# One hybrid transformer layer: SSD and attention branches, then feed-forward

A Trainium2 kernel in Tile, and a series of changes to it. Each change is traced through the code, then its result is given.

For most of its projections the kernel splits each fp32 operand into an F32R high and low part and multiplies with the three matmuls of `mm3`. Most weights stream through `load_next` and `next_w` into the `whi` and `wlo` ring, as a rule one tile ahead of use. An SSD loop and an attention loop over 16 heads interleave with projection jobs popped from `fill`, and a feed-forward stage in two halves ends the layer. The sums of squares taken by `row_sums` are deferred in `later` and issued on TensorE by `flush`. Tile assigns slots from pools such as `gp`, `wp` and `zp` and orders the engines by the dependences it traces.

## The inputs

The reference program's inputs, by name, type and shape:

~~~text
x: float32 [1, 512, 1024]
c: float32 [1, 1024]
norm1_w: float32 [1, 1024]
norm2_w: float32 [1, 1024]
w_ada: float32 [1, 1024, 6144]
b_ada: float32 [1, 6144]
w_in: float32 [1, 1024, 6160]
conv_w: float32 [1, 4, 2048]
conv_b: float32 [1, 2048]
dt_bias: float32 [1, 16]
a_log: float32 [1, 16]
d_skip: float32 [1, 16]
ssd_norm_w: float32 [1, 1024]
q_norm_w: float32 [1, 64]
k_norm_w: float32 [1, 64]
attn_norm_w: float32 [1, 1024]
w_out: float32 [1, 2048, 1024]
w_ff1: float32 [1, 1024, 4096]
w_ff2: float32 [1, 4096, 1024]
~~~

## The kernel

This version passes the check below.

~~~python
import itertools
import math
from contextlib import ExitStack
import concourse.bass as bass
import concourse.tile as tile
from concourse import mybir
from concourse.masks import make_identity
from concourse._compat import with_exitstack
F32 = mybir.dt.float32
F32R = mybir.dt.float32r
I32 = mybir.dt.int32
AF = mybir.ActivationFunctionType
OP = mybir.AluOpType
DEP = mybir.DependencyInfo(mybir.DependencyClass.NoSync, mybir.DependencyReason.DATA)
P = 128
T = 512
D = 1024
KT = D // P
NEG = -1.0e30
EPS = 1e-6
BLK = [512, 384, 256, 128]
OFF = [0, 512, 1024, 896]
CAUSAL = 1280
V_N1, V_N2, V_SN, V_AN, V_DS = 0, 8, 16, 24, 32
V_BA, V_CW, V_CB, V_QN, V_KN, V_DT, V_AL = 40, 88, 152, 168, 169, 170, 186
NV = 202
PSUM_BUFS = dict(d=3, s=3, o=1, m=1)
KOUT = [8, 12, 0, 1, 9, 13]
XBC_REST = [2, 3, 10, 14, 4, 5, 11, 15, 6, 7]
@with_exitstack
def tile_hybrid_layer(ctx, tc, xT, vec, c_row, ada_e, ada_r, w_a, w_dt, w_x, w_z, w_v, w_qk,
                      w_o, w_f1a, w_f1, w_f2, out):
    nc = tc.nc
    PSUM = bass.MemoryType.PSUM
    def f(ap):
        return ap.bitcast(F32)
    constp = ctx.enter_context(tc.tile_pool(name="constp", bufs=1))
    wp = ctx.enter_context(tc.tile_pool(name="wp", bufs=2))
    hp = ctx.enter_context(tc.tile_pool(name="hp", bufs=16))
    gp = ctx.enter_context(tc.tile_pool(name="gp", bufs=9))
    dramp = ctx.enter_context(tc.tile_pool(name="dramp", bufs=1, space=bass.MemoryType.DRAM))
    ps = ctx.enter_context(tc.tile_pool(name="ps", bufs=1, space=PSUM))
    def bank(tag):
        return ps.tile([P, T], F32, tag=tag, name="ps_" + tag,
                       bufs=PSUM_BUFS[tag])
    def ftile():
        return gp.tile([P, T], F32, tag="f2", name="f2")
    batch = {"set": None, "marker": None, "members": []}
    SETS = {AF.Exp: "natural_log_exp_and_others", AF.Ln: "natural_log_exp_and_others",
            AF.Silu: "silu_and_others"}
    def act(out_, in_, func, **kw):
        if batch["set"] != SETS[func]:
            m = nc.scalar.preload_act_table_set(SETS[func])
            for i in batch["members"]:
                tc.add_manual_dep(m.ins, i, DEP, reason="table set")
            batch.update(set=SETS[func], marker=m.ins.name, members=[])
        ins = nc.scalar.activation(out_, in_, func, **kw)
        tc.add_manual_dep(ins.ins, batch["marker"], DEP, reason="table set")
        batch["members"].append(ins.ins.name)
        return ins
    vecs = constp.tile([P, NV], F32, name="vecs")
    nc.sync.dma_start(vecs, vec)
    def col(base, i=0, n=P):
        return vecs[:n, base + i:base + i + 1]
    ident = constp.tile([P, P], F32, name="ident")
    make_identity(nc, ident)
    one_f = constp.tile([P, 1], F32, name="one_f")
    nc.vector.memset(one_f, 1.0)
    one_r = constp.tile([P, P], F32R, name="one_r")
    nc.vector.tensor_copy(one_r, one_f.to_broadcast([P, P]))
    def split(hi, lo, src, heng=None, leng=None):
        if heng is nc.scalar:
            a = nc.scalar.copy(hi, src)
        else:
            a = nc.vector.tensor_copy(hi, src)
        return a, (leng or nc.vector).tensor_tensor(lo, src, f(hi), op=OP.subtract)
    def split_scaled(hi, lo, src, w):
        nc.scalar.activation(hi, src, AF.Copy, scale=w)
        nc.vector.scalar_tensor_tensor(lo, src, w, f(hi), op0=OP.mult, op1=OP.subtract)
    def split_shifted(hi, lo, src, b):
        nc.scalar.activation(hi, src, AF.Identity, bias=b, scale=1.0)
        return nc.vector.scalar_tensor_tensor(lo, src, b, f(hi), op0=OP.add, op1=OP.subtract)
    def rsqrt(dst, ssq, n, rows, pool_tile):
        m, r, t = pool_tile(), pool_tile(), pool_tile()
        m, r, t = m[:rows], r[:rows], t[:rows]
        nc.vector.tensor_scalar(m, ssq, 1.0 / n, EPS, op0=OP.mult, op1=OP.add)
        act(t, m, AF.Ln)
        act(r, t, AF.Exp, scale=-0.5)
        sq = nc.scalar.activation(t, r, AF.Square)
        nc.vector.scalar_tensor_tensor(t, t, -0.5, m, op0=OP.mult, op1=OP.mult)
        dst = m if dst is None else dst
        end = nc.vector.scalar_tensor_tensor(dst, t, 1.5, r, op0=OP.add, op1=OP.mult)
        chain[:] = [sq.ins.name, end.ins.name]
        return dst
    chain = []
    def pinned(ins, pin=True):
        if pin:
            tc.keep_in_program_order(ins)
    def mm3(dst, lh, ll, rh, rl, start, stop, pin=False):
        pinned(nc.tensor.matmul(dst, lhsT=lh, rhs=rh, start=start, stop=False), pin)
        nc.tensor.matmul(dst, lhsT=lh, rhs=rl, start=False, stop=False)
        nc.tensor.matmul(dst, lhsT=ll, rhs=rh, start=False, stop=stop)
    def both_parts(p, both, rh, rl, start, stop):
        nc.tensor.matmul(p, lhsT=both, rhs=rh, start=start, stop=False)
        nc.tensor.matmul(p, lhsT=both, rhs=rl, start=False, stop=stop)
    SIX = 6 * P
    pools = {}
    def ring():
        return (wp.tile([P, D], F32R, tag="whi", name="whi", bufs=3),
                wp.tile([P, D], F32R, tag="wlo", name="wlo", bufs=3))
    def in_late():
        return [pools["late"].tile([P, D], F32R, tag="lw", name="lw", bufs=4) for _ in range(2)]
    def in_f1():
        return [pools["f1"].tile([P, T], F32R, tag="f1w", name="f1w", bufs=8) for _ in range(2)]
    def in_ff():
        return (pools["ff"].tile([P, T], F32R, tag="uh", name="f1h"),
                pools["ff"].tile([P, T], F32R, tag="ul", name="f1l"))
    plan = [(w_a[k], SIX, 1, ring) for k in range(KT)]
    plan += [(w_x[n], D, n > 1, ring) for n in range(10)] + [(w_z[n], D, 1, ring) for n in range(8)]
    for n in range(8):
        plan += [(w, D, 1, ring) for w in (w_qk[2 * n], w_qk[2 * n + 1], w_v[n])]
    plan += [(w_o[n], D, n < 9, in_late if n in (12, 13) else ring) for n in range(16)]
    plan += [(w_f1a[k], T, 1, in_f1 if k < 4 else in_ff) for k in range(KT)]
    for half in range(2):
        plan += [(w_f1[16 * half + n - 4], D, 0, ring) for n in range(0 if half else 4, 16)]
        plan += [(w_f2[16 * half + n], D, 0, ring) for n in range(16)]
    ready = []
    behind = {}
    def load_next():
        if plan:
            src, width, pool, place = plan.pop(0)
            raw = wp.tile([P, D], F32, tag="wraw", name="wraw", bufs=3)
            nc.sync.dma_start(raw[:, :width], src)
            hi, lo = place()
            ins = split(hi[:, :width], lo[:, :width], raw[:, :width], nc.scalar,
                        nc.gpsimd if pool else nc.vector)
            if width in behind:
                for i, n in zip(ins, behind[width]):
                    tc.add_manual_dep(i.ins, n, DEP, reason="order")
            ready.append((hi, lo))
    def next_w(ahead=1):
        while len(ready) <= ahead and plan:
            load_next()
        return ready.pop(0)
    def mm_tile(p, w, rh, rl, k0=0, k1=KT):
        hi, lo = w
        for k in range(k0, k0 + KT):
            s = slice((k - k0) * P, (k - k0 + 1) * P)
            mm3(p, hi[:, s], lo[:, s], rh[k], rl[k], k == 0, k == k1 - 1)
    def dense(rh, rl):
        p = bank("d")
        mm_tile(p, next_w(), rh, rl)
        return p
    def six_banks():
        return [bank(t) for t in "dddsss"]
    ALL = slice(0, T)
    HALF = (slice(0, T // 2), slice(T // 2, T))
    def mm_all(accs, k, w, rh, rl, t=ALL, opened=False):
        for n in range(len(accs)):
            mm_out(accs, n, k, w, rh, rl, t, opened)
    def mm_out(accs, n, k, w, rh, rl, t=ALL, opened=False):
        hi, lo = w
        s = slice(n * P, (n + 1) * P)
        mm3(accs[n][:, t], hi[:, s], lo[:, s], rh[k][:, t], rl[k][:, t], k == 0 and not opened,
            k == KT - 1)
    def sumsq(dst, src, first, eng=None):
        if first:
            nc.scalar.activation(dst, src, AF.Square)
        else:
            s = ftile()
            nc.scalar.activation(s, src, AF.Square)
            (eng or nc.vector).tensor_add(dst, dst, s)
    def sum_parts(acc, t=ALL):
        sh = gp.tile([P, T], F32R, tag="sh", name="sh", bufs=1)[:, t]
        sl = gp.tile([P, T], F32R, tag="sl", name="sl", bufs=1)[:, t]
        split(sh, sl, acc[:, t])
        return sh, sl
    def colsum(sh, sl, t=ALL):
        p = bank("m")[:, t]
        pinned(nc.tensor.matmul(p, lhsT=one_r, rhs=sh, start=True, stop=False))
        nc.tensor.matmul(p, lhsT=one_r, rhs=sl, start=False, stop=True)
        return p
    x8 = ctx.enter_context(tc.tile_pool(name="x8", bufs=8))
    hh, hl = [], []
    dtc = constp.tile([P, 4, 16], F32, name="dtc")
    nac = constp.tile([P, 4, 16], F32, name="nac")
    arow_d = dramp.tile([16, CAUSAL], F32, name="arow_d")
    cs_d = dramp.tile([1, D], F32, name="cs_d")
    def weigh(dst, w, c):
        return nc.vector.tensor_tensor_reduce(out=w, in0=w, in1=c, scale=1.0, scalar=0.0,
                                              op0=OP.mult, op1=OP.add, accum_out=dst)
    with tc.tile_pool(name="startp", bufs=1) as sp:
        crow, ctmp = [sp.tile([KT, P], F32, name=n) for n in ("crow", "ctmp")]
        nc.sync.dma_start(crow, c_row.rearrange("o (k p) -> (o k) p", k=KT))
        pick = sp.tile([KT, KT, P], F32, name="pick")
        nc.gpsimd.memset(pick, 1.0)
        nc.gpsimd.affine_select(pick, pick, pattern=[[-1, KT], [0, P]], base=0,
                                channel_multiplier=1, compare_op=OP.is_equal, fill=0.0)
        act(ctmp, crow, AF.Exp, scale=-1.0)
        nc.vector.tensor_scalar(ctmp, ctmp, 1.0, None, op0=OP.add)
        nc.vector.reciprocal(ctmp, ctmp)
        nc.vector.tensor_mul(crow, crow, ctmp)
        cs = sp.tile([P, D], F32, name="cs")
        def spread():
            pc = bank("s"), bank("s")
            for k in range(KT):
                nc.tensor.matmul(pc[k // 4][:, k % 4 * P:(k % 4 + 1) * P], lhsT=pick[:, k, :],
                                 rhs=crow, start=True, stop=True)
            for h in range(2):
                nc.vector.tensor_copy(cs[:, h * T:(h + 1) * T], pc[h])
        def ada_load(k):
            w = sp.tile([P, 2, D], F32, tag="wa", name="wa", bufs=3)
            for j in (1, 0):
                nc.sync.dma_start(w[:, j, :], ada_e[k, :, j, :])
            return w
        xt = []
        ssq = sp.tile([P, T], F32, name="ssq1")
        for k in range(KT):
            t = sp.tile([P, T], F32, tag="xt", name="xt", bufs=8)
            nc.sync.dma_start(t, xT[k * P:(k + 1) * P, :])
            xt.append(t)
            sumsq(ssq, t, k == 0)
            if k == 3:
                spread()
        w0 = ada_load(0)
        nc.sync.dma_start(cs_d.rearrange("o (k p) -> (o k) p", k=KT), crow)
        wdt_raw = sp.tile([P, P], F32, name="wdt_raw")
        nc.sync.dma_start(wdt_raw, w_dt)
        wdt = sp.tile([P, KT, 48], F32R, name="wdt")
        zero = sp.tile([P, KT * 48], F32, name="zero")
        nc.gpsimd.memset(zero, 0.0)
        nc.gpsimd.tensor_copy(wdt.rearrange("p k c -> p (k c)"), zero)
        wdt_k = wdt_raw.rearrange("p (k c) -> p k c", k=KT)
        r4 = sp.tile([P, 4], F32, name="r4")
        pm = bank("m")
        for j in range(4):
            nc.tensor.matmul(pm[:, j:j + 1], lhsT=ssq[:, j * P:(j + 1) * P], rhs=one_f,
                             start=True, stop=True)
        sc0 = sp.tile([P, 2], F32, tag="sc", name="sc", bufs=2)
        w_end = weigh(sc0[:, 1:2], w0[:, 1, :], cs)
        rsqrt(r4, pm[:, :4], D, P, lambda: sp.tile([P, 4], F32, tag="r4t", name="r4t", bufs=3))
        behind[SIX] = chain[:]
        load_next()
        behind.clear()
        split(wdt[:, :, :16], wdt[:, :, 32:], wdt_k)
        r1 = bank("o")
        for j in range(4):
            nc.tensor.matmul(r1[:, j * P:(j + 1) * P], rhs=ident, start=True, stop=True,
                             lhsT=r4[:, j:j + 1].to_broadcast([P, P]))
        accs = six_banks()
        dtp = bank("m")
        scaled = [chain[1]]
        def prepare(k):
            if k == 0:
                w = w0
            else:
                w = ada_load(k)
                load_next()
            sc = sc0 if k == 0 else sp.tile([P, 2], F32, tag="sc", name="sc", bufs=2)
            for j in (1, 0) if k else (0,):
                ins = weigh(sc[:, j:j + 1], w[:, j, :], cs)
                if k or j == 0:
                    tc.add_manual_dep(ins.ins, scaled[-1], DEP, reason="order")
            nc.vector.tensor_scalar(sc[:, 1:2], sc[:, 1:2], col(V_BA, 8 + k), 1.0,
                                    op0=OP.add, op1=OP.add)
            nc.vector.tensor_mul(sc[:, 1:2], sc[:, 1:2], col(V_N1, k))
            nc.vector.tensor_add(sc[:, 0:1], sc[:, 0:1], col(V_BA, k))
            xr = ftile()
            a = hp.tile([P, T], F32R, tag="h", name="hh")
            b = hp.tile([P, T], F32R, tag="h", name="hl")
            for t in (ALL,) if k else HALF:
                ins = nc.vector.scalar_tensor_tensor(xr[:, t], xt[k][:, t], sc[:, 1:2], r1[:, t],
                                                     op0=OP.mult, op1=OP.mult)
                split_shifted(a[:, t], b[:, t], xr[:, t], sc[:, 0:1])
            scaled.append(ins.ins.name)
            hh.append(a)
            hl.append(b)
        def dt_mm(k):
            both_parts(dtp[:48], wdt[:, k, :], hh[k], hl[k], k == 0, k == KT - 1)
        prepare(0)
        for k in range(KT):
            if k + 1 < KT:
                prepare(k + 1)
            if k < KT - 2:
                w = next_w()
                for t in (ALL,) if k else HALF:
                    mm_all(accs, k, w, hh, hl, t, t == HALF[1])
                dt_mm(k)
        ws = [next_w(0), next_w(0)]
        for k in (KT - 2, KT - 1):
            dt_mm(k)
        for n in range(6):
            for k in (KT - 2, KT - 1):
                mm_out(accs, n, k, ws[k - KT + 2], hh, hl)
    mask = constp.tile([P, T], F32, tag="mask", name="mask")
    selT = constp.tile([P, 4 * P], F32R, name="selT")
    rhl = constp.tile([P, T], F32R, name="rhl")
    selm = constp.tile([P, P + 6], F32R, name="selm")
    gsum = constp.tile([P, P + 3], F32R, name="gsum")
    gsel = constp.tile([P, 4], F32R, name="gsel")
    def make_masks():
        di, dj = ftile().bitcast(I32), ftile().bitcast(I32)
        wc, we = ftile(), ftile()
        nc.gpsimd.iota(di, pattern=[[-1, T]], base=T - P, channel_multiplier=1)
        nc.vector.memset(wc, 1.0)
        nc.gpsimd.affine_select(wc, wc, pattern=[[1, T]], base=2 * P - T, channel_multiplier=-1,
                                compare_op=OP.is_ge, fill=0.0)
        for m in (3, 15):
            nc.vector.tensor_scalar(dj, di, m, None, op0=OP.bitwise_and)
            nc.vector.tensor_copy(we, dj)
            nc.vector.tensor_scalar(we, we, 0.0, None, op0=OP.is_equal)
            nc.vector.tensor_add(wc, wc, we)
        nc.gpsimd.affine_select(wc, wc, pattern=[[-1, T]], base=T - P, channel_multiplier=1,
                                compare_op=OP.is_ge, fill=0.0)
        nc.vector.tensor_scalar(mask, wc, 0.0, NEG, op0=OP.is_equal, op1=OP.mult)
        for n in (2, 3):
            nc.vector.tensor_scalar(we, wc, float(n), math.log(n), op0=OP.is_equal, op1=OP.mult)
            nc.vector.tensor_add(mask, mask, we)
        sf, sg = ftile(), ftile()
        nc.vector.memset(sf, 1.0)
        nc.gpsimd.affine_select(sf[:8], sf[:8], pattern=[[-2, 4], [-1, 2], [0, 64]], base=0,
                                channel_multiplier=1, compare_op=OP.is_equal, fill=0.0)
        nc.vector.memset(sg, 0.0)
        nc.vector.memset(sg[:12, :4], 1.0)
        nc.gpsimd.affine_select(sg[:12, :4], sg[:12, :4], pattern=[[-1, 4]], base=-8,
                                channel_multiplier=1, compare_op=OP.is_equal, fill=0.0)
        nc.vector.memset(sg[:64, 22:23], 1.0)
        nc.vector.memset(sg[64:, 23:24], 1.0)
        nc.vector.memset(sg[:, 187:188], 0.25)
        nc.vector.tensor_copy(selm, sg[:, 16:P + 22])
        nc.vector.tensor_copy(gsum, sg[:, 176:P + 179])
        nc.vector.tensor_copy(rhl, sg[:, T - 1:].to_broadcast([P, T]))
        for d, r in ((selT, sf[:8]), (gsel, sg[:12, :4])):
            nc.vector.tensor_copy(d, sg[:, T - 1:].to_broadcast([P, d.shape[1]]))
            nc.vector.tensor_copy(d[:r.shape[0]], r)
            nc.vector.tensor_copy(d[32:32 + r.shape[0]], r)
    modc = constp.tile([P, 4, KT], F32, name="modc")
    adac = constp.tile([P, 4, 16], F32, name="adac")
    def ada_steps(m, cs, ws, after=None):
        def load(n):
            r, h = (8 * m + n // 2) * P, n % 2 * T
            nc.sync.dma_start(ws[n % 2], ada_r[r:r + P, h:h + T])
        load(0)
        for n in range(16):
            yield
            if n < 15:
                load(n + 1)
            ins = weigh(adac[:, m, n:n + 1], ws[n % 2], cs[n % 2])
            if after and n == 0:
                tc.add_manual_dep(ins.ins, after, DEP, reason="order")
        a = adac[:, m, :].rearrange("p (n h) -> p n h", h=2)
        nc.vector.tensor_add(modc[:, m, :], a[:, :, 0], a[:, :, 1])
        nc.vector.tensor_add(modc[:, m, :], modc[:, m, :],
                             vecs[:, V_BA + 16 + 8 * m:V_BA + 24 + 8 * m])
    def ada_tiles(tile_):
        t = [tile_() for _ in range(4)]
        for h in range(2):
            nc.sync.dma_start(t[h], cs_d[:, h * T:(h + 1) * T].to_broadcast([P, T]))
        return t[:2], t[2:]
    def ada_run(steps, n):
        for _ in range(n):
            next(steps, None)
    early = ExitStack()
    work = early.enter_context(tc.tile_pool(name="work", bufs=2))
    rawp = early.enter_context(tc.tile_pool(name="rawp", bufs=4))
    def wide(tag, dt_):
        return work.tile([P, CAUSAL], dt_, tag=tag, name="wk_" + tag)
    aneg = constp.tile([P, 16], F32, name="aneg")
    def dt_raw():
        z_ = rawp.tile([P, T], F32, tag="raw", name="z_", bufs=6)[:48]
        nc.vector.tensor_copy(z_, dtp[:48])
        return z_
    def dt_cols(z_):
        pt = bank("o")
        for j in range(4):
            nc.tensor.transpose(pt[:, j * 48:(j + 1) * 48], z_[:, j * P:(j + 1) * P],
                                ident[:48, :48])
        pj = pt[:, :192].rearrange("p (j c) -> p j c", j=4)
        rows = lambda base: vecs[:, base:base + 16].unsqueeze(1).to_broadcast([P, 4, 16])
        small = rawp.tile([P, T], F32, tag="raw", name="dt_small", bufs=6)
        z, u, s2, q = [small[:, 64 * i:64 * (i + 1)] for i in range(4)]
        act(aneg, vecs[:, V_AL:V_AL + 16], AF.Exp)
        z3 = z.rearrange("p (j h) -> p j h", j=4)
        nc.vector.tensor_add(z3, pj[:, :, :16], rows(V_DT))
        nc.vector.tensor_add(z3, z3, pj[:, :, 32:])
        nc.vector.tensor_scalar(u, z, -1.0, None, op0=OP.mult)
        nc.vector.tensor_tensor(u, u, z, op=OP.min)
        act(u, u, AF.Exp)
        def finish():
            nc.vector.tensor_scalar(q, u, 2.0, None, op0=OP.add)
            nc.vector.reciprocal(q, q)
            nc.vector.tensor_mul(u, u, q)
            nc.vector.tensor_mul(s2, u, u)
            nc.vector.tensor_scalar(q, s2, 1.0 / 17.0, None, op0=OP.mult)
            for n in (15, 13, 11, 9, 7, 5, 3):
                nc.vector.scalar_tensor_tensor(q, q, 1.0 / n, s2, op0=OP.add, op1=OP.mult)
            nc.vector.scalar_tensor_tensor(q, q, 1.0, u, op0=OP.add, op1=OP.mult)
            nc.vector.tensor_scalar(z, z, 0.0, None, op0=OP.max)
            nc.vector.scalar_tensor_tensor(dtc.rearrange("p j h -> p (j h)"), q, 2.0, z,
                                           op0=OP.mult, op1=OP.add)
            s3 = s2.rearrange("p (j h) -> p j h", j=4)
            nc.vector.scalar_tensor_tensor(s3, dtc, -1.0,
                                           aneg.unsqueeze(1).to_broadcast([P, 4, 16]),
                                           op0=OP.mult, op1=OP.mult)
            return s2
        return finish
    def dt_sums(s2):
        pt = bank("o")
        for j in range(4):
            pinned(nc.tensor.transpose(pt[:16, j * P:(j + 1) * P], s2[:, j * 16:(j + 1) * 16],
                                       ident), j == 0)
        arow = wide("A", F32)[:16]
        for j in range(4):
            nc.vector.tensor_tensor_scan(arow[:, OFF[j]:OFF[j] + BLK[j]],
                                         one_f[:16].to_broadcast([16, BLK[j]]),
                                         pt[:16, j * P:], initial=0.0, op0=OP.mult, op1=OP.add)
        nc.sync.dma_start(arow_d, arow)
        return arow
    def sum_cols(arow):
        pt = bank("o")
        for j in range(4):
            pinned(nc.tensor.transpose(pt[:, j * 16:(j + 1) * 16], arow[:, OFF[j]:OFF[j] + P],
                                       ident[:16, :16]), j == 0)
        nc.vector.tensor_scalar(nac.rearrange("p j h -> p (j h)"), pt[:, :64], -1.0, None,
                                op0=OP.mult)
    ssd = ExitStack()
    bcp = ssd.enter_context(tc.tile_pool(name="bcp", bufs=1))
    xs, cb, xdt, zt, BC = [None] * 8, {}, {}, [], {}
    def conv(p, c):
        dst = x8.tile([P, T], F32, tag="x8", name="xs") if c < 8 else ftile()
        acc = ftile()
        w = lambda i: vecs[:, V_CW + 4 * c + i:V_CW + 4 * c + i + 1]
        nc.scalar.activation(acc, p, AF.Identity, bias=col(V_CB, c), scale=w(3))
        for i in (2, 1, 0):
            d = 3 - i
            nc.vector.scalar_tensor_tensor(acc[:, d:], p[:, :T - d], w(i), acc[:, d:],
                                           op0=OP.mult, op1=OP.add)
        held, conv_held[:] = conv_held[:], [lambda: conv_end(c, dst, acc)]
        for end in held:
            end()
    conv_held = []
    def conv_end(c, dst, acc):
        tc.keep_in_program_order(act(dst, acc, AF.Silu))
        if c < 8:
            xs[c] = dst
        else:
            t = bcp.tile([P, 2 * T], F32R, tag="xd" if c % 4 == 1 else "bc", name="bc", bufs=2)
            a, b = t[:, :T], t[:, T:]
            split(a, b, dst)
            BC[c] = (a, b)
    def make_cb(g):
        bh, bl = BC[8 + g]
        ch, cl = BC[12 + g]
        t = bcp.tile([P, CAUSAL], F32, tag="cb", name="cb", bufs=3)
        p0, p13, p2 = bank("s"), bank("s"), bank("s")
        for j, p in ((0, p0), (1, p13), (3, p13[:, 384:]), (2, p2)):
            s = slice(j * P, (j + 1) * P)
            mm3(p[:, :BLK[j]], bh[:, s], bl[:, s], ch[:, j * P:], cl[:, j * P:], True, True,
                pin=j == 0)
        nc.scalar.copy(t[:, :512], p0)
        nc.scalar.copy(t[:, 512:1024], p13)
        nc.scalar.copy(t[:, 1024:], p2[:, :256])
        cb[g] = t
    def parts(t):
        return t.rearrange("p (i e s c) -> p i e s c", i=4, e=2, s=2)
    def weighted_sum(p, t, e, Wh, Wl):
        W = Wh, Wl
        for n, (j, i) in enumerate(((0, 0), (0, 1), (1, 0), (1, 1), (2, 0), (3, 0), (2, 1), (3, 1))):
            m = (2 * j + e) * P
            nc.tensor.matmul(p[:, j * P:], lhsT=t[:, m:m + P], rhs=W[i][:, OFF[j]:OFF[j] + BLK[j]],
                             start=n == 0, stop=n == 7)
    def ssd_pair(c):
        pt = bank("s")
        for i in range(4):
            s = slice(i * P, (i + 1) * P)
            nc.tensor.transpose(pt[:, s], xs[c][:, s], ident)
        d = ftile()
        t = xdt[c] = bcp.tile([P, 2 * T], F32R, tag="xd", name="xd", bufs=2)
        v = lambda ap: ap.rearrange("p (i e c) -> p i e c", i=4, e=2)
        nc.vector.tensor_mul(v(d), v(pt), dtc[:, :, 2 * c:2 * c + 2].unsqueeze(3)
                             .to_broadcast([P, 4, 2, 64]))
        split(parts(t)[:, :, :, 0, :], parts(t)[:, :, :, 1, :], v(d), nc.scalar)
    def ssd_scores(h):
        A = wide("A", F32)
        nc.sync.dma_start(A, arow_d[h:h + 1, :].to_broadcast([P, CAUSAL]))
        for d in (A[:, :1024].rearrange("p (j q) -> p j q", j=2)[:, :, :P],
                  A[:, 896:1152].rearrange("p (j q) -> p j q", j=2)):
            nc.gpsimd.affine_select(d, d, pattern=[[0, 2], [1, P]], base=0, channel_multiplier=-1,
                                    compare_op=OP.is_ge, fill=NEG)
        for j in range(4):
            s = slice(OFF[j], OFF[j] + BLK[j])
            act(A[:, s], A[:, s], AF.Exp, bias=nac[:, j, h:h + 1])
        nc.vector.tensor_mul(A, A, cb[h // 4])
        Gh, Gl = wide("H", F32R), wide("L", F32R)
        split(Gh, Gl, A, nc.scalar)
        return Gh, Gl
    def ssd_out(h, Gh, Gl):
        c, e = h // 2, h % 2
        p = bank("o")
        weighted_sum(p, xdt[c], e, Gh, Gl)
        r = slice(e * 64, e * 64 + 64)
        nc.vector.scalar_tensor_tensor(xs[c][r], xs[c][r], vecs[r, V_DS + c:V_DS + c + 1], p[:64],
                                       op0=OP.mult, op1=OP.add)
        nc.vector.tensor_add(xs[c][r], xs[c][r], p[64:])
    def gate_sum(g, b):
        acc = ftile()
        for n, c in enumerate((2 * g, 2 * g + 1)):
            nc.gpsimd.tensor_mul(xs[c], xs[c], zt[c])
            sumsq(acc, xs[c], n == 0)
        row_sums(b, acc, gsum[:, 3 - g:P + 3 - g])
    def gate_norm(g):
        p = bank("s")
        pinned(nc.tensor.matmul(p, lhsT=gsel[:, g:g + 1].to_broadcast([P, P]), rhs=rhl,
                                start=True, stop=True))
        r = ftile()
        nc.scalar.copy(r, p)
        for c in (2 * g, 2 * g + 1):
            nc.gpsimd.tensor_mul(xs[c], xs[c], r)
    def z_job(n):
        p = dense(hh, hl)
        z = zp.tile([P, T], F32, tag="z8", name="z8")
        if n < 2:
            act(z, p, AF.Silu)
        else:
            nc.scalar.copy(z, p)
        zt.append(z)
    qs = constp.tile([P, 1], F32, name="qs")
    nc.vector.tensor_scalar(qs, col(V_QN), 64.0 ** -0.5, None, op0=OP.mult)
    raws, vts, pqs, stacks, yatt = {}, {}, {}, {}, []
    later = []
    def flush():
        while later:
            later.pop(0)()
    def row_sums(b, sq, w, start=False, stop=False, src=None):
        sh = gp.tile([P, T], F32R, tag="sh", name="sh", bufs=1)
        sl = gp.tile([P, T], F32R, tag="sl", name="sl", bufs=1)
        if src is None:
            nc.scalar.copy(sh, sq)
        else:
            nc.scalar.activation(sh, src, AF.Square)
        nc.gpsimd.tensor_tensor(sl, sq, f(sh), op=OP.subtract)
        def sums():
            pinned(nc.tensor.matmul(pqs[b], lhsT=w, rhs=sh, start=start, stop=False))
            nc.tensor.matmul(pqs[b], lhsT=w, rhs=sl, start=False, stop=stop)
        later.append(sums)
    def qk_job(b, i):
        p = dense(hh, hl)
        flush()
        if i == 0:
            pqs[b] = bank("m")
        t = rawp.tile([P, T], F32, tag="raw", name="raw", bufs=6)
        nc.scalar.copy(t, p)
        sq = ftile()
        nc.scalar.activation(sq, p, AF.Square)
        row_sums(b, sq, selm[:, 6 - 2 * i:P + 6 - 2 * i], i == 0, i == 3, src=p)
        raws[b, i] = t
    def v_job(pair):
        p = dense(hh, hl)
        flush()
        t = rawp.tile([P, T], F32, tag="vt", name="vt")
        nc.scalar.copy(t, p)
        vts[pair] = t
    def qk_rows(b):
        flush()
        r = rsqrt(None, pqs[b][:12], 64, 12, ftile)
        split(rhl[:12], rhl[32:44], r)
    def qk_scale(pair):
        b = pair // 2
        for i in (2 * (pair % 2), 2 * (pair % 2) + 1):
            pr = bank("s")
            w = selT[:, i * P:(i + 1) * P]
            pinned(nc.tensor.matmul(pr, lhsT=w, rhs=rhl, start=True, stop=True))
            t = raws[b, i]
            nc.vector.scalar_tensor_tensor(t, t, col(V_KN) if i % 2 else qs, pr,
                                           op0=OP.mult, op1=OP.mult)
    def qk_stack(pair):
        b, i = pair // 2, 2 * (pair % 2)
        q, k = raws[b, i], raws[b, i + 1]
        QA, QB, KA, KB = [qp.tile([P, T], F32R, tag=f"st{e}", name="st") for e in range(4)]
        ql = qp.tile([P, T], F32R, tag="ql", name="ql")
        qh, kh, kl = [qp.tile([P, T], F32R, tag=t, name=t, bufs=1) for t in ("qh", "kh", "kl")]
        split(qh, ql, q, nc.scalar)
        for d, s in ((QA[:64], qh[:64]), (QA[64:], qh[:64]), (QB[:64], qh[64:]), (QB[64:], qh[64:])):
            nc.scalar.dma_start(f(d), f(s))
        split(kh, kl, k, nc.scalar)
        for d, s in ((KA[:64], kh[:64]), (KB[64:], kh[64:]), (KA[64:], kl[:64]), (KB[:64], kl[64:])):
            nc.sync.dma_start(f(d), f(s))
        stacks[pair] = (QA, QB, ql, KA, KB)
    vhl = {}
    def v_pair(pair):
        pt = bank("s")
        for i in range(4):
            s = slice(i * P, (i + 1) * P)
            nc.tensor.transpose(pt[:, s], vts[pair][:, s], ident)
        t = vhl[pair] = qp.tile([P, 2 * T], F32R, tag="vhl", name="vhl")
        for e in range(2):
            split(parts(t)[:, :, e, 0, :], parts(t)[:, :, e, 1, :],
                  pt.rearrange("p (i e c) -> p i e c", i=4, e=2)[:, :, e, :], nc.scalar)
    QOFF = [896, 1024, 512, 0]
    def scores(h):
        pair, e = h // 2, h % 2
        QA, QB, ql, KA, KB = stacks[pair]
        Qs, Ks = (QA, KA) if e == 0 else (QB, KB)
        r = slice(e * 64, e * 64 + 64)
        A = wide("A", F32)
        p3, p20, p1 = bank("s"), bank("s"), bank("s")
        qt = ((3, p3), (2, p20), (0, p20[:, 384:]), (1, p1))
        for i, lo in ((0, 0), (1, 0), (0, 1), (1, 1), (2, 0), (3, 0), (2, 1), (3, 1)):
            i, p = qt[i]
            s, n = slice(i * P, (i + 1) * P), (i + 1) * P
            if lo:
                nc.tensor.matmul(p[:, :n], lhsT=ql[r, s], rhs=Ks[r, :n], start=False, stop=True)
            else:
                nc.tensor.matmul(p[:, :n], lhsT=Qs[:, s], rhs=Ks[:, :n], start=True, stop=False)
        st = qp.tile([P, 16], F32, tag="stat", name="stat", bufs=4)
        for i, p in qt:
            n = (i + 1) * P
            nc.vector.tensor_tensor_reduce(out=A[:, QOFF[i]:QOFF[i] + n], in0=p[:, :n],
                                           in1=mask[:, T - n:], scale=1.0, scalar=NEG,
                                           op0=OP.add, op1=OP.max, accum_out=st[:, i:i + 1])
        nc.vector.tensor_scalar(st[:, 4:8], st[:, 0:4], -1.0, None, op0=OP.mult)
        for i, _ in qt:
            a = A[:, QOFF[i]:QOFF[i] + (i + 1) * P]
            act(a, a, AF.Exp, bias=st[:, 4 + i:5 + i], accum_out=st[:, 8 + i:9 + i])
        nc.vector.reciprocal(st[:, 12:16], st[:, 8:12])
        return A, st
    def norm(h, A, st):
        for i in (3, 2, 0, 1):
            a = A[:, QOFF[i]:QOFF[i] + (i + 1) * P]
            nc.scalar.activation(a, a, AF.Copy, scale=st[:, 12 + i:13 + i])
    def flip(h, A, st):
        Ph, Pl = wide("H", F32R), wide("L", F32R)
        p0, p13, p2 = bank("s"), bank("s"), bank("s")
        for j, p in ((0, p0), (1, p13), (3, p13[:, 384:]), (2, p2)):
            for i in range(j, 4):
                nc.tensor.transpose(p[:, (i - j) * P:(i - j + 1) * P],
                                    A[:, QOFF[i] + j * P:QOFF[i] + (j + 1) * P], ident)
        for p, a, n in ((p0, 0, 512), (p13, 512, 512), (p2, 1024, 256)):
            split(Ph[:, a:a + n], Pl[:, a:a + n], p[:, :n], nc.scalar)
        return Ph, Pl
    def attend(h, Ph, Pl):
        pair, e = h // 2, h % 2
        if e == 0:
            yatt.append(zp.tile([P, T], F32, tag="z8", name="ya"))
        p = bank("o")
        weighted_sum(p, vhl[pair], e, Ph, Pl)
        r = slice(e * 64, e * 64 + 64)
        y = yatt[pair]
        nc.scalar.copy(y[r], p[:64])
        nc.vector.tensor_add(y[r], y[r], p[64:])
        if e == 1:
            sumsq(ssq_a, y, pair == 0, nc.gpsimd if h < 15 else nc.vector)
    x1 = [None] * 8
    def out_add(n, p):
        t = x8.tile([P, T], F32, tag="x8", name="x1")
        nc.sync.dma_start(t, xT[n * P:(n + 1) * P, :])
        x1[n] = t
        nc.vector.scalar_tensor_tensor(x1[n], p, modc[:, 0, n:n + 1], x1[n],
                                       op0=OP.mult, op1=OP.add)
    adap = tc.tile_pool(name="adap", bufs=1, side="right")
    adapool = adap.__enter__()
    steps = ada_steps(0, *ada_tiles(lambda: adapool.tile([P, T], F32, tag="ada", name="ada",
                                                         bufs=4)))
    finish = dt_cols(dt_raw())
    conv(accs[0], KOUT[0])
    conv(accs[1], KOUT[1])
    for n, c in enumerate(XBC_REST):
        p = dense(hh, hl)
        if n in (2, 4, 6):
            make_cb(n // 2 - 1)
        conv(p, c)
        if n < 2:
            for i in (2 * n + 2, 2 * n + 3):
                conv(accs[i], KOUT[i])
        if n >= 4:
            ada_run(steps, 2)
        if n == 4:
            arow = dt_sums(finish())
        if n == 8:
            sum_cols(arow)
            make_masks()
    conv_held.pop()()
    ada_run(steps, 99)
    adap.__exit__(None, None, None)
    zctx = ExitStack()
    zp = zctx.enter_context(tc.tile_pool(name="zp", bufs=8, side="right"))
    for n in range(2):
        z_job(n)
    fill = [lambda n=n: z_job(n) for n in range(2, 8)]
    def pair_jobs(p):
        b, i = p // 2, 2 * (p % 2)
        def last():
            v_job(p)
            if i:
                qk_rows(b)
        return [lambda: qk_job(b, i), lambda: qk_job(b, i + 1), last]
    def run_fill(n):
        for _ in range(n):
            if fill:
                fill.pop(0)()
    for p in range(3):
        fill += pair_jobs(p)
    GATE_SUM, GATE_NORM = (8, 9, 14, 18), (12, 12, 19, 24)
    def gates(i):
        for g in range(4):
            if GATE_SUM[g] == i:
                gate_sum(g, max(g - 1, 0))
        for g in range(4):
            if GATE_NORM[g] == i:
                gate_norm(g)
    pend = None
    ssd_pair(0)
    for h in range(16):
        g = ssd_scores(h)
        if pend:
            ssd_out(*pend)
        if h % 2 and h < 15:
            ssd_pair(h // 2 + 1)
        pend = (h, *g)
        if h == 6:
            make_cb(3)
        run_fill(1)
        if h == 7:
            for z in zt[2:]:
                act(z, z, AF.Silu)
        gates(h)
        if h == 14:
            qk_scale(0)
    ssd_out(*pend)
    run_fill(99)
    ssd.close()
    att = ExitStack()
    qp = att.enter_context(tc.tile_pool(name="qp", bufs=2))
    ssq_a = qp.tile([P, T], F32, name="ssq_a", bufs=1)
    yh, yl = [], []
    def y_split():
        for c in range(8):
            a = hp.tile([P, T], F32R, tag="h", name="yh")
            b = hp.tile([P, T], F32R, tag="h", name="yl")
            split_scaled(a, b, xs[c], col(V_SN, c))
            yh.append(a)
            yl.append(b)
    for p in range(3, 8):
        fill += pair_jobs(p)
    fill.append(y_split)
    fill += [lambda n=n: out_add(n, dense(yh, yl)) for n in range(8)]
    ah, al = [None] * 8, [None] * 8
    def ya_split(c, pool, tag, bufs):
        a = pool.tile([P, T], F32R, tag=tag, name="ah", bufs=bufs)
        b = pool.tile([P, T], F32R, tag=tag, name="al", bufs=bufs)
        split_scaled(a, b, yatt[c], col(V_AN, c))
        ah[c], al[c] = a, b
    def ya_wide(c, tag):
        t = wide(tag, F32R)
        ah[c], al[c] = t[:, :T], t[:, T:2 * T]
        split_scaled(ah[c], al[c], yatt[c], col(V_AN, c))
    ada = ada_tiles(lambda: zp.tile([P, T], F32, tag="z8", name="ada"))
    steps = itertools.chain(*(ada_steps(m, *ada) for m in (1, 2)))
    qk_stack(0)
    v_pair(0)
    soft, last = None, None
    for h in range(16):
        pair, e = h // 2, h % 2
        if soft:
            norm(*soft)
        A = scores(h)
        run_fill(1)
        if last:
            attend(*last)
        if pair < 7:
            if e == 0:
                qk_scale(pair + 1)
            else:
                qk_stack(pair + 1)
                v_pair(pair + 1)
        last = (soft[0], *flip(*soft)) if soft else None
        soft = (h, *A)
        gates(16 + h)
        if h < 8:
            ada_run(steps, 4)
        if e == 0:
            run_fill(1)
    for c in range(3):
        ya_split(c, rawp, "raw", 6)
    ada_run(steps, 99)
    attend(*last)
    norm(*soft)
    attend(soft[0], *flip(*soft))
    for c in (3, 4):
        ya_split(c, rawp, "vt", 4)
    run_fill(99)
    flush()
    for c, tag in ((5, "H"), (6, "L"), (7, "H")):
        ya_wide(c, tag)
    pa = sum_parts(ssq_a)
    att.close()
    late = early.enter_context(tc.tile_pool(name="late", bufs=1))
    ra = late.tile([P, T], F32, name="ra")
    ssq2 = constp.tile([P, T], F32, tag="mask", name="ssq2")
    zctx.close()
    pools["late"] = late
    pools["f1"] = ctx.enter_context(tc.tile_pool(name="f1p", bufs=1, side="right"))
    def att_add(n, p, t=ALL):
        u = ftile()[:, t]
        nc.vector.scalar_tensor_tensor(u, p[:, t], modc[:, 0, n:n + 1], ra[:, t],
                                       op0=OP.mult, op1=OP.mult)
        x = x1[n][:, t]
        nc.vector.tensor_add(x, x, u)
        if n == 0:
            nc.scalar.activation(ssq2[:, t], x, AF.Square)
        else:
            u = ftile()[:, t]
            nc.scalar.activation(u, x, AF.Square)
            nc.vector.tensor_add(ssq2[:, t], ssq2[:, t], u)
    r2 = constp.tile([P, T], F32, name="r2")
    g2 = constp.tile([P, KT], F32, name="g2")
    nc.vector.scalar_tensor_tensor(g2, modc[:, 2, :], 1.0, vecs[:, V_N2:V_N2 + KT],
                                   op0=OP.add, op1=OP.mult)
    h2h = [hp.tile([P, T], F32R, tag="h", name="h2h") for _ in range(KT)]
    h2l = [hp.tile([P, T], F32R, tag="h", name="h2l") for _ in range(KT)]
    def norm2(t):
        p = colsum(*sum_parts(ssq2, t), t)
        rsqrt(r2[:, t], p, D, P, lambda: ftile()[:, t])
    def make_h2(t, cs=range(KT)):
        for c in cs:
            u = ftile()[:, t]
            nc.vector.scalar_tensor_tensor(u, x1[c][:, t], g2[:, c:c + 1], r2[:, t],
                                           op0=OP.mult, op1=OP.mult)
            ins = split_shifted(h2h[c][:, t], h2l[c][:, t], u, modc[:, 1, c:c + 1])
        return ins.ins.name
    ps_ = [bank(t) for t in ("d", "d", "s", "s")]
    for n, p in enumerate(ps_):
        mm_tile(p, next_w(2 if n == 3 else 1), ah, al)
        if n == 1:
            pa = colsum(*pa)
            rsqrt(ra, pa, D, P, ftile)
    for n, p in enumerate(ps_):
        att_add(n, p)
    ws = [next_w() for _ in range(4)]
    for i, t in enumerate(HALF):
        for j, n in enumerate((4, 5, 6, 7) if i == 0 else (6, 7, 4, 5)):
            p = bank("d")
            mm_tile(p[:, t], ws[n - 4], [a[:, t] for a in ah], [a[:, t] for a in al])
            if (i, j) == (1, 0):
                norm2(HALF[0])
            if (i, j) == (1, 2):
                make_h2(HALF[0], range(3))
            att_add(n, p, t)
    make_h2(HALF[0], range(3, KT))
    early.close()
    with tc.tile_pool(name="ffp", bufs=16) as fp:
        pools["ff"] = fp
        accs = six_banks()[:4]
        ws = []
        for k in range(KT):
            ws.append(next_w())
            mm_all(accs, k, ws[k], h2h, h2l, HALF[0])
            if k == 0:
                norm2(HALF[1])
                behind[D] = chain[:]
                end = make_h2(HALF[1])
        for k in range(KT):
            mm_all(accs, k, ws[k], h2h, h2l, HALF[1])
        behind.clear()
        steps = ada_steps(3, *ada_tiles(lambda: fp.tile([P, T], F32, tag="ada", name="ada",
                                                        bufs=4)), after=end)
        for half in range(2):
            uh, ul = [], []
            for n in range(16):
                p = accs[n] if half == 0 and n < 4 else dense(h2h, h2l)
                t = ftile()
                nc.scalar.activation(t, p, AF.Relu)
                nc.scalar.activation(t, t, AF.Square)
                a = fp.tile([P, T], F32R, tag="uh", name="uh")
                b = fp.tile([P, T], F32R, tag="ul", name="ul")
                split(a, b, t)
                uh.append(a)
                ul.append(b)
                if n >= 7:
                    ada_run(steps, 2)
            for n in range(8):
                ws = [next_w(), next_w()]
                for t in HALF if (half, n) == (1, 7) else (ALL,):
                    p = bank("d")
                    for i in range(2):
                        mm_tile(p[:, t], ws[i], [a[:, t] for a in uh], [b[:, t] for b in ul],
                                i * KT, 16)
                    nc.vector.scalar_tensor_tensor(x1[n][:, t], p[:, t], modc[:, 3, n:n + 1],
                                                   x1[n][:, t], op0=OP.mult, op1=OP.add)
                    if half == 1:
                        nc.sync.dma_start(out[n * P:(n + 1) * P, t], x1[n][:, t])
def _tiles(w):
    import numpy as np
    k, n = w.shape
    return np.ascontiguousarray(
        w.reshape(k // P, P, n // P, P).transpose(2, 1, 0, 3)).reshape(n // P, P, k)
def kernel(**inputs):
    import numpy as np
    import concourse.bacc as bacc
    from concourse.bass_utils import run_bass_kernel_spmd
    g = {k: np.asarray(v) for k, v in inputs.items()}
    def cols(v):
        return v.reshape(-1, P).T
    w_in = g["w_in"][0]
    seg = lambda a, b: _tiles(np.ascontiguousarray(w_in[:, a:b]))
    wx = seg(1024, 3072)
    wq, wk = seg(3088, 4112), seg(4112, 5136)
    vec = np.zeros((P, NV), np.float32)
    vec[:, V_N1:V_N1 + 8] = cols(g["norm1_w"][0])
    vec[:, V_N2:V_N2 + 8] = cols(g["norm2_w"][0])
    vec[:, V_SN:V_SN + 8] = cols(g["ssd_norm_w"][0])
    vec[:, V_AN:V_AN + 8] = cols(g["attn_norm_w"][0])
    vec[:, V_DS:V_DS + 8] = cols(np.repeat(g["d_skip"][0], 64))
    vec[:, V_BA:V_BA + 48] = cols(g["b_ada"][0])
    vec[:, V_CW:V_CW + 64] = g["conv_w"][0].reshape(4, 16, P).transpose(2, 1, 0).reshape(P, 64)
    vec[:, V_CB:V_CB + 16] = cols(g["conv_b"][0])
    vec[:, V_QN] = np.tile(g["q_norm_w"][0], 2)
    vec[:, V_KN] = np.tile(g["k_norm_w"][0], 2)
    vec[:, V_DT:V_DT + 16] = g["dt_bias"][0]
    vec[:, V_AL:V_AL + 16] = g["a_log"][0]
    ada = g["w_ada"][0]
    ada_e = ada[:, :2048].T.reshape(2, 8, P, D).transpose(1, 2, 0, 3)
    outer = lambda ts: np.concatenate([t.reshape(P, KT, 1, P) for t in ts],
                                      axis=2).transpose(1, 0, 2, 3).reshape(KT, P, len(ts) * P)
    w_qk = np.stack([w[n] for n in range(8) for w in (wq, wk)])
    wf1 = _tiles(g["w_ff1"][0])
    wo = g["w_out"][0]
    w_f2 = g["w_ff2"][0]
    ins = {
        "xT": g["x"][0].T,
        "vec": vec,
        "c_row": g["c"],
        "ada_e": ada_e,
        "ada_r": ada[:, 2048:].T,
        "w_a": outer([wx[c] for c in KOUT]),
        "w_dt": w_in[:, 3072:3088].reshape(KT, P, 16).transpose(1, 0, 2).reshape(P, P),
        "w_x": np.stack([wx[c] for c in XBC_REST]),
        "w_z": seg(0, 1024),
        "w_v": seg(5136, 6160),
        "w_qk": w_qk,
        "w_o": np.concatenate([_tiles(wo[:D]), _tiles(wo[D:])]),
        "w_f1a": outer(wf1[:4]),
        "w_f1": wf1[4:],
        "w_f2": np.stack([_tiles(w_f2[(2 * h + q) * D:(2 * h + q + 1) * D])[n]
                          for h in range(2) for n in range(8) for q in range(2)]),
    }
    nc = bacc.Bacc("TRN2", target_bir_lowering=False, num_devices=1,
                   dynamic_dma_scratch_size=1024)
    arrays, args = {}, []
    for name, a in ins.items():
        a = np.ascontiguousarray(a)
        arrays[f"in_{name}_dram"] = a
        args.append(nc.dram_tensor(f"in_{name}_dram", a.shape, mybir.dt.from_np(a.dtype),
                                   kind="ExternalInput").ap())
    args.append(nc.dram_tensor("out_0_dram", (D, T), F32, kind="ExternalOutput").ap())
    with tile.TileContext(nc) as tc:
        tile_hybrid_layer(tc, *args)
    r = run_bass_kernel_spmd(nc, [arrays], core_ids=[0])
    return np.ascontiguousarray(r.results[0]["out_0_dram"].T).reshape(1, T, D)
~~~

## The check

Each version is built for the chip and then run in the instruction-level simulator with its race detector on. The run must end, and the outputs must be finite and agree with the reference within bounds. A version can fail by a data race (a PSUM bank conflict among them), a semaphore race, a deadlock, NaN or inf, wrong values, a read of memory that it has not written, or a refusal by the build. The simulator fills memory that was never written with NaN and refuses most reads of bytes that still belong to an earlier tile. Tile gives a tile its slot at its first write; tiles of one tag take their slots in the order in which the code first writes them, while other ready work may be reordered; a deadlock over slots is found when the kernel is built.

## Change 1, to the kernel above

~~~diff
--- before.py
+++ after.py
@@ -499,9 +499,11 @@
         p = bank("o")
         weighted_sum(p, xdt[c], e, Gh, Gl)
         r = slice(e * 64, e * 64 + 64)
+        u = ftile()
+        nc.vector.tensor_copy(u[r], p[64:])
         nc.vector.scalar_tensor_tensor(xs[c][r], xs[c][r], vecs[r, V_DS + c:V_DS + c + 1], p[:64],
                                        op0=OP.mult, op1=OP.add)
-        nc.vector.tensor_add(xs[c][r], xs[c][r], p[64:])
+        nc.gpsimd.tensor_add(xs[c][r], xs[c][r], u[r])
     def gate_sum(g, b):
         acc = ftile()
         for n, c in enumerate((2 * g, 2 * g + 1)):
@@ -531,14 +533,10 @@
     def flush():
         while later:
             later.pop(0)()
-    def row_sums(b, sq, w, start=False, stop=False, src=None):
+    def row_sums(b, sq, w, start=False, stop=False):
         sh = gp.tile([P, T], F32R, tag="sh", name="sh", bufs=1)
         sl = gp.tile([P, T], F32R, tag="sl", name="sl", bufs=1)
-        if src is None:
-            nc.scalar.copy(sh, sq)
-        else:
-            nc.scalar.activation(sh, src, AF.Square)
-        nc.gpsimd.tensor_tensor(sl, sq, f(sh), op=OP.subtract)
+        split(sh, sl, sq)
         def sums():
             pinned(nc.tensor.matmul(pqs[b], lhsT=w, rhs=sh, start=start, stop=False))
             nc.tensor.matmul(pqs[b], lhsT=w, rhs=sl, start=False, stop=stop)
@@ -552,7 +550,7 @@
         nc.scalar.copy(t, p)
         sq = ftile()
         nc.scalar.activation(sq, p, AF.Square)
-        row_sums(b, sq, selm[:, 6 - 2 * i:P + 6 - 2 * i], i == 0, i == 3, src=p)
+        row_sums(b, sq, selm[:, 6 - 2 * i:P + 6 - 2 * i], i == 0, i == 3)
         raws[b, i] = t
     def v_job(pair):
         p = dense(hh, hl)
~~~

The change has `ssd_out` copy `p[64:]` into an `ftile` and add it to `xs[c]` on GpSimd, and has `row_sums` build `sh` and `sl` on VectorE through `split`. Two things are to be checked: whether each `u` gets an `f2` slot without waiting on work queued behind it, and whether the single `sh` and `sl` slots are released by `sums` before the next VectorE write.

`ssd_out` writes `u[r]` with `nc.vector.tensor_copy`, and its only reader, `nc.gpsimd.tensor_add`, stands two statements later. Tag `f2` has nine slots. In the SSD loop the other `f2` tiles are read by the statements that follow their writes, with one delay. At h = 9 `gate_sum(1, 0)` comes after `qk_job(0, 2)`, so its `acc` stays until the `flush()` of h = 10 issues that job's `sums`. First writes between the two are `s` and one `u`, so three of nine slots are enough. GpSimd reads SBUF only, on the partitions of `xs[c][r]`, and the unwritten half of `u` is never read.

`qk_job` and `v_job` call `flush()` after `dense`, so the pending `sums` is traced before the next `split` in `qk_job`. Only `gate_sum(1, 0)` and, at attention h = 2, `gate_sum(3, 2)` arrive with one closure pending. Their `split` waits for two matmuls that read the old `sh`, `sl` and `w`, and nothing `split` writes. `later` issues those first, so the wait ends.

Verdict: it passes the check.

Result: the version passed the check.

## Change 2, to the kernel above

~~~diff
--- before.py
+++ after.py
@@ -784,7 +784,6 @@
         ya_split(c, rawp, "raw", 6)
     ada_run(steps, 99)
     attend(*last)
-    norm(*soft)
     attend(soft[0], *flip(*soft))
     for c in (3, 4):
         ya_split(c, rawp, "vt", 4)
@@ -944,8 +943,7 @@
         "w_f2": np.stack([_tiles(w_f2[(2 * h + q) * D:(2 * h + q + 1) * D])[n]
                           for h in range(2) for n in range(8) for q in range(2)]),
     }
-    nc = bacc.Bacc("TRN2", target_bir_lowering=False, num_devices=1,
-                   dynamic_dma_scratch_size=1024)
+    nc = bacc.Bacc("TRN2", target_bir_lowering=False, num_devices=1)
     arrays, args = {}, []
     for name, a in ins.items():
         a = np.ascontiguousarray(a)
~~~

The change removes the `norm(*soft)` call ahead of the final `flip` and builds the kernel with the default DMA scratch size instead of 1024. Two things are to be checked: whether head 15's `A` holds normalised weights when `flip` reads it, and whether all pools live at one time fit in SBUF beside the default scratch.

The attention loop calls `norm(*soft)` at the start of iterations h = 1 to 15, which covers heads 0 to 14. Head 15 is stored by `soft = (h, *A)` in the last iteration, and the removed line was its only scaling. `flip` therefore transposes plain exponentials for that head, and the upper half of `yatt[7]` would be wrong. Those bytes are written, so only a run could show it, and the build comes first.

When `zp` opens, `constp`, `wp`, `hp`, `gp`, `x8`, `work`, `rawp` and `bcp` are live. Per partition `wp` takes three tags of three 4 KiB slots, 36 KiB; `hp` 32; `gp` 18 + 2 + 2 = 22; `x8` 16; `work` six 5 KiB slots, 30; `rawp` 12 + 8 = 20; `bcp` 8 + 8 + 15 = 31. With just under 12 KiB of `constp` that is about 199 KiB. The Trainium skill's SBUF page gives 224 KiB less a 16 KiB descriptor scratch, 208 KiB. Some 9 KiB remain. `adap`, closed before `zp` opens, needs 8 of them and fits; the eight 2 KiB `z8` slots need 16, so `zp` cannot be placed.

Verdict: the build refuses it.

Result: the version was refused by the build.

~~~text
ValueError: Not enough space for pool "zp" with 16 kb per partition, max_allocated=0 in MemoryType.SB. There was 8.90625 kb per partition left
  Pool allocated at kernel.py:686
  line 955, in kernel: tile_hybrid_layer(tc, *args)
~~~

## Change 3, to the kernel above

~~~diff
--- before.py
+++ after.py
@@ -106,8 +106,8 @@
     SIX = 6 * P
     pools = {}
     def ring():
-        return (wp.tile([P, D], F32R, tag="whi", name="whi", bufs=3),
-                wp.tile([P, D], F32R, tag="wlo", name="wlo", bufs=3))
+        return (wp.tile([P, D], F32R, tag="whi", name="whi"),
+                wp.tile([P, D], F32R, tag="wlo", name="wlo"))
     def in_late():
         return [pools["late"].tile([P, D], F32R, tag="lw", name="lw", bufs=4) for _ in range(2)]
     def in_f1():
@@ -292,12 +292,17 @@
         for n in range(6):
             for k in (KT - 2, KT - 1):
                 mm_out(accs, n, k, ws[k - KT + 2], hh, hl)
+    trim = constp.tile([P, P], F32, name="trim")
     mask = constp.tile([P, T], F32, tag="mask", name="mask")
     selT = constp.tile([P, 4 * P], F32R, name="selT")
     rhl = constp.tile([P, T], F32R, name="rhl")
     selm = constp.tile([P, P + 6], F32R, name="selm")
     gsum = constp.tile([P, P + 3], F32R, name="gsum")
     gsel = constp.tile([P, 4], F32R, name="gsel")
+    def make_trim():
+        nc.gpsimd.memset(trim, 0.0)
+        nc.gpsimd.affine_select(trim, trim, pattern=[[1, P]], base=0, channel_multiplier=-1,
+                                compare_op=OP.is_ge, fill=NEG)
     def make_masks():
         di, dj = ftile().bitcast(I32), ftile().bitcast(I32)
         wc, we = ftile(), ftile()
@@ -485,8 +490,7 @@
         nc.sync.dma_start(A, arow_d[h:h + 1, :].to_broadcast([P, CAUSAL]))
         for d in (A[:, :1024].rearrange("p (j q) -> p j q", j=2)[:, :, :P],
                   A[:, 896:1152].rearrange("p (j q) -> p j q", j=2)):
-            nc.gpsimd.affine_select(d, d, pattern=[[0, 2], [1, P]], base=0, channel_multiplier=-1,
-                                    compare_op=OP.is_ge, fill=NEG)
+            nc.vector.tensor_add(d, d, trim.unsqueeze(1).to_broadcast([P, 2, P]))
         for j in range(4):
             s = slice(OFF[j], OFF[j] + BLK[j])
             act(A[:, s], A[:, s], AF.Exp, bias=nac[:, j, h:h + 1])
@@ -552,7 +556,7 @@
         nc.scalar.copy(t, p)
         sq = ftile()
         nc.scalar.activation(sq, p, AF.Square)
-        row_sums(b, sq, selm[:, 6 - 2 * i:P + 6 - 2 * i], i == 0, i == 3, src=p)
+        row_sums(b, sq, selm[:, 6 - 2 * i:P + 6 - 2 * i], i == 0, i == 3)
         raws[b, i] = t
     def v_job(pair):
         p = dense(hh, hl)
@@ -578,13 +582,14 @@
         q, k = raws[b, i], raws[b, i + 1]
         QA, QB, KA, KB = [qp.tile([P, T], F32R, tag=f"st{e}", name="st") for e in range(4)]
         ql = qp.tile([P, T], F32R, tag="ql", name="ql")
-        qh, kh, kl = [qp.tile([P, T], F32R, tag=t, name=t, bufs=1) for t in ("qh", "kh", "kl")]
-        split(qh, ql, q, nc.scalar)
-        for d, s in ((QA[:64], qh[:64]), (QA[64:], qh[:64]), (QB[:64], qh[64:]), (QB[64:], qh[64:])):
-            nc.scalar.dma_start(f(d), f(s))
-        split(kh, kl, k, nc.scalar)
-        for d, s in ((KA[:64], kh[:64]), (KB[64:], kh[64:]), (KA[64:], kl[:64]), (KB[:64], kl[64:])):
-            nc.sync.dma_start(f(d), f(s))
+        for A, B, t in ((QA, QB, q), (KA, KB, k)):
+            nc.scalar.copy(A[:64], t[:64])
+            nc.scalar.copy(B[64:], t[64:])
+        nc.scalar.dma_start(f(QA[64:]), f(QA[:64]))
+        nc.scalar.dma_start(f(QB[:64]), f(QB[64:]))
+        for d, t, u in ((ql[:64], q[:64], QA[:64]), (ql[64:], q[64:], QB[64:]),
+                        (KA[64:], k[:64], KA[:64]), (KB[:64], k[64:], KB[64:])):
+            nc.vector.tensor_tensor(d, t, f(u), op=OP.subtract)
         stacks[pair] = (QA, QB, ql, KA, KB)
     vhl = {}
     def v_pair(pair):
@@ -623,12 +628,11 @@
             a = A[:, QOFF[i]:QOFF[i] + (i + 1) * P]
             act(a, a, AF.Exp, bias=st[:, 4 + i:5 + i], accum_out=st[:, 8 + i:9 + i])
         nc.vector.reciprocal(st[:, 12:16], st[:, 8:12])
-        return A, st
-    def norm(h, A, st):
-        for i in (3, 2, 0, 1):
+        for i, _ in qt:
             a = A[:, QOFF[i]:QOFF[i] + (i + 1) * P]
-            nc.scalar.activation(a, a, AF.Copy, scale=st[:, 12 + i:13 + i])
-    def flip(h, A, st):
+            nc.vector.tensor_scalar(a, a, st[:, 12 + i:13 + i], None, op0=OP.mult)
+        return A
+    def flip(h, A):
         Ph, Pl = wide("H", F32R), wide("L", F32R)
         p0, p13, p2 = bank("s"), bank("s"), bank("s")
         for j, p in ((0, p0), (1, p13), (3, p13[:, 384:]), (2, p2)):
@@ -674,6 +678,8 @@
                 conv(accs[i], KOUT[i])
         if n >= 4:
             ada_run(steps, 2)
+        if n == 2:
+            make_trim()
         if n == 4:
             arow = dt_sums(finish())
         if n == 8:
@@ -761,8 +767,6 @@
     soft, last = None, None
     for h in range(16):
         pair, e = h // 2, h % 2
-        if soft:
-            norm(*soft)
         A = scores(h)
         run_fill(1)
         if last:
@@ -774,7 +778,7 @@
                 qk_stack(pair + 1)
                 v_pair(pair + 1)
         last = (soft[0], *flip(*soft)) if soft else None
-        soft = (h, *A)
+        soft = (h, A)
         gates(16 + h)
         if h < 8:
             ada_run(steps, 4)
@@ -784,7 +788,6 @@
         ya_split(c, rawp, "raw", 6)
     ada_run(steps, 99)
     attend(*last)
-    norm(*soft)
     attend(soft[0], *flip(*soft))
     for c in (3, 4):
         ya_split(c, rawp, "vt", 4)
@@ -944,8 +947,7 @@
         "w_f2": np.stack([_tiles(w_f2[(2 * h + q) * D:(2 * h + q + 1) * D])[n]
                           for h in range(2) for n in range(8) for q in range(2)]),
     }
-    nc = bacc.Bacc("TRN2", target_bir_lowering=False, num_devices=1,
-                   dynamic_dma_scratch_size=1024)
+    nc = bacc.Bacc("TRN2", target_bir_lowering=False, num_devices=1)
     arrays, args = {}, []
     for name, a in ins.items():
         a = np.ascontiguousarray(a)
~~~

The change gives `whi` and `wlo` two slots, masks SSD scores by adding `trim`, normalises inside `scores`, rebuilds `qk_stack` without staging tiles, drops `src=p`, and uses the default DMA scratch. Two things are to be checked: whether `next_w` can load ahead with two slots while `ws` holds two pairs, and whether all concurrently live pools fit in SBUF beside that scratch.

In the feed-forward loop one pair already stands in `ready`. The first `next_w()` loads a second pair and pops the first; the second call loads a third, while `plan` lasts, and pops the second. The third pair's `split` needs the first pair's `whi` and `wlo` slots, which `mm_tile(p[:, t], ws[0], ...)` frees. Those matmuls read their own pair, `uh` and `ul`, never the third pair, so they run and the slots return. Of the four `w_o` tiles held together, 12 and 13 lie in `lw`, leaving two for the ring.

`wp` is now 8 + 8 + 12 = 28 KiB, and `trim` brings `constp` to about 12.4. With `hp` 32, `gp` 22, `x8` 16, `work` 30, `rawp` 20, `bcp` 31 and `zp` 16 the sum is 207.4 KiB, inside the 208 that the Trainium skill's SBUF page leaves beside a 16 KiB scratch. Without `qh`, `kh` and `kl`, `qp` is 30.25 KiB, less than `bcp` whose place it takes. `late` is 18 KiB in that same place, and the 72 KiB of `ffp` open after `work`, `rawp` and `late` have closed, about 198 KiB in all with the 16 of `f1p`.

`make_trim` runs before `ssd_scores` reads `trim`, and adding `NEG` makes the later `Exp` zero at the places that `affine_select` used to fill. `qk_stack` rounds `q` and `k` straight into `QA`, `QB`, `KA` and `KB` and subtracts those from `q` and `k`, which gives the same parts as before. `scores` now scales every head.

Verdict: it passes the check.

Result: the version passed the check.

## Change 4, on top of change 3

~~~diff
--- before.py
+++ after.py
@@ -503,9 +503,11 @@
         p = bank("o")
         weighted_sum(p, xdt[c], e, Gh, Gl)
         r = slice(e * 64, e * 64 + 64)
+        u = ftile()
+        nc.vector.tensor_copy(u[r], p[64:])
         nc.vector.scalar_tensor_tensor(xs[c][r], xs[c][r], vecs[r, V_DS + c:V_DS + c + 1], p[:64],
                                        op0=OP.mult, op1=OP.add)
-        nc.vector.tensor_add(xs[c][r], xs[c][r], p[64:])
+        nc.gpsimd.tensor_add(xs[c][r], xs[c][r], u[r])
     def gate_sum(g, b):
         acc = ftile()
         for n, c in enumerate((2 * g, 2 * g + 1)):
@@ -535,14 +537,10 @@
     def flush():
         while later:
             later.pop(0)()
-    def row_sums(b, sq, w, start=False, stop=False, src=None):
+    def row_sums(b, sq, w, start=False, stop=False):
         sh = gp.tile([P, T], F32R, tag="sh", name="sh", bufs=1)
         sl = gp.tile([P, T], F32R, tag="sl", name="sl", bufs=1)
-        if src is None:
-            nc.scalar.copy(sh, sq)
-        else:
-            nc.scalar.activation(sh, src, AF.Square)
-        nc.gpsimd.tensor_tensor(sl, sq, f(sh), op=OP.subtract)
+        split(sh, sl, sq)
         def sums():
             pinned(nc.tensor.matmul(pqs[b], lhsT=w, rhs=sh, start=start, stop=False))
             nc.tensor.matmul(pqs[b], lhsT=w, rhs=sl, start=False, stop=stop)
~~~

The change moves the second `xs[c]` addition in `ssd_out` to GpSimd through an SBUF copy `u`, and makes `row_sums` use `split` on VectorE with no `src` argument. Two things are to be checked: whether the nine `f2` slots can serve `u` in code order without a circular wait, and whether `sh` and `sl` are free of pending `sums` matmuls when `split` rewrites them.

Each of the 16 `ssd_out` calls takes one `f2` tile: VectorE fills `u[r]` from `p[64:]`, and GpSimd adds it into `xs[c][r]`. The copy needs only `p`, whose `weighted_sum` reads `xdt[c]`, `Gh` and `Gl`, none of them in `f2`. A circle would need nine earlier `f2` tiles held by work behind `u`. Only `acc` of `gate_sum(1, 0)` at h = 9 is held so, until the `flush()` inside `qk_job(0, 3)` at h = 10. After `acc` come `s` and the `u` of `ssd_out(9)` before that flush, three slots of nine.

`row_sums` has one `sh` and one `sl` slot. At h = 6, 7, 9, 10, 12 and 13 `qk_job` calls `flush()` before it, and at h = 8 and 14 `v_job` does so before `gate_sum`. At h = 9, and at attention h = 2, `gate_sum` meets one pending closure. Its VectorE `split` waits on that closure's two matmuls; they depend on the old `sh` and `sl`, and `later` pops them before the new closure. `split` then writes free slots.

Verdict: it passes the check.

Result: the version passed the check.

## Change 5, to the kernel above

~~~diff
--- before.py
+++ after.py
@@ -106,8 +106,8 @@
     SIX = 6 * P
     pools = {}
     def ring():
-        return (wp.tile([P, D], F32R, tag="whi", name="whi", bufs=3),
-                wp.tile([P, D], F32R, tag="wlo", name="wlo", bufs=3))
+        return (wp.tile([P, D], F32R, tag="whi", name="whi"),
+                wp.tile([P, D], F32R, tag="wlo", name="wlo"))
     def in_late():
         return [pools["late"].tile([P, D], F32R, tag="lw", name="lw", bufs=4) for _ in range(2)]
     def in_f1():
~~~

The change drops `bufs=3` from `whi` and `wlo` in `ring`, so both tags take the two slots of pool `wp`. Two things are to be checked: whether the third load issued while `ws = [next_w(), next_w()]` holds two pairs can wait for a slot without blocking their matmuls, and whether the four `w_o` tiles held together before `att_add` need at most two ring slots.

The feed-forward loop over eight outputs starts each `n` with one pair in `ready`. Its first `next_w()` loads one more and pops the first pair; its second loads a third, while `plan` lasts, and pops the second. The third pair's `nc.scalar.copy` into `hi` therefore precedes, in code, the matmuls on `ws[0]`, and with two slots it waits for them. Those matmuls take `ws[0]`, `uh` and `ul`, all written earlier, and a `d` bank that earlier `Relu` reads or output additions release. None of them reads the third pair, and its raw data has a slot of its own among the three of `wraw`. The wait ends when `mm_tile` has used `ws[0]`.

Before `att_add` on outputs 4 to 7, `ws = [next_w() for _ in range(4)]` takes `w_o` 12 to 15. The plan sends `n in (12, 13)` to `in_late`, four `lw` slots for their four tiles. Tiles 14 and 15 take two ring slots, freed by the matmuls of 10 and 11 already traced. The load after 15 is `w_f1a[0]`, which `in_f1` places in `f1w`, so no third ring slot is asked for. The two pairs that `next_w(0)` takes together at the start are both in `ready` already, so those calls load nothing.

Verdict: it passes the check.

Result: the version passed the check.
